# A change to a kernel

A Trainium2 kernel in raw Bass. Each change is traced through the code before it is run; then its result is given, and at the end why.

## The inputs

From the reference program:

~~~python
D_MODEL = 1024
BATCH = 1
SEQ = 256
DEPTH = 2
CHUNK = 64
EPS = 1e-6
NEG_INF = -1e30
HEAD_DIM = 64
N_Q_HEADS = 8
N_KV_HEADS = 2
Q_WIDTH = N_Q_HEADS * HEAD_DIM
KV_WIDTH = N_KV_HEADS * HEAD_DIM
WINDOW = 128
WINDOW_CHUNKS = WINDOW // CHUNK
ROPE_THETA = 500000.0
ROT_DIM = HEAD_DIM // 4
LRU_WIDTH = D_MODEL // 2
LRU_BLOCKS = 8
LRU_BLOCK = LRU_WIDTH // LRU_BLOCKS
CONV_WIDTH = 4
LRU_C = 8.0
IN_SPLITS = (Q_WIDTH, Q_WIDTH + KV_WIDTH, Q_WIDTH + 2 * KV_WIDTH, Q_WIDTH + 2 * KV_WIDTH + LRU_WIDTH)
IN_WIDTH = Q_WIDTH + 2 * KV_WIDTH + 2 * LRU_WIDTH
MIX_WIDTH = Q_WIDTH + LRU_WIDTH
SSM_GROUP = 16
SSM_GROUPS = D_MODEL // SSM_GROUP
SSM_STATE = 64
DT_MIN = 0.001
DT_MAX = 0.1
N_GROUPS = 4
EXPERTS_PER_GROUP = 4
N_EXPERTS = N_GROUPS * EXPERTS_PER_GROUP
TOP_K = 2
D_FF_EXPERT = 512
N_AB = (DEPTH + 1) // 2
N_C = DEPTH // 2
kernel_name = "hybrid_swa_rglru_s5_hmoe_block"
~~~

The reference program's inputs, by name, type and shape:

~~~text
x: float32 [1, 256, 1024]
c: float32 [1, 1024]
positions: int32 [1, 256]
ada_w: float32 [2, 1024, 6144]
ada_b: float32 [2, 6144]
norm_mix_g: float32 [2, 1024]
norm_ffn_g: float32 [2, 1024]
ab_w_in: float32 [1, 1024, 1792]
ab_sinks: float32 [1, 8]
ab_conv_w: float32 [1, 4, 512]
ab_conv_b: float32 [1, 512]
ab_gate_a_w: float32 [1, 8, 64, 64]
ab_gate_a_b: float32 [1, 512]
ab_gate_x_w: float32 [1, 8, 64, 64]
ab_gate_x_b: float32 [1, 512]
ab_lambda: float32 [1, 512]
ab_w_out: float32 [1, 1024, 1024]
s5_a_re: float32 [1, 64, 64]
s5_a_im: float32 [1, 64, 64]
s5_log_dt: float32 [1, 64]
s5_b_re: float32 [1, 64, 64, 16]
s5_b_im: float32 [1, 64, 64, 16]
s5_c_re: float32 [1, 64, 16, 64]
s5_c_im: float32 [1, 64, 16, 64]
s5_d: float32 [1, 64, 16]
s5_glu_w: float32 [1, 1024, 2048]
s5_glu_b: float32 [1, 2048]
moe_wg: float32 [2, 1024, 4]
moe_bg: float32 [2, 4]
moe_we: float32 [2, 1024, 4, 4]
moe_be: float32 [2, 4, 4]
moe_w1: float32 [2, 16, 1024, 512]
moe_w3: float32 [2, 16, 1024, 512]
moe_w2: float32 [2, 16, 512, 1024]
final_g: float32 [1024]
~~~

## The kernel

This version passes the check below. Parts that the changes do not touch are left out, as marked.

~~~python
from contextlib import ExitStack
import concourse.bass as bass
from concourse import mybir
F32 = mybir.dt.float32
I32 = mybir.dt.int32
ALU = mybir.AluOpType
ACT = mybir.ActivationFunctionType
AX = mybir.AxisListType
P = 128
D = 1024
T = 256
NB = T // P
KD = D // P
HALF = 512
CHUNK = 64
HEAD = 64
NQ, NKV = 8, 2
# ... lines 18 to 23 left out
NG, EPG = 4, 4
NR = NG + NG * EPG
FF = 512
KF = FF // P
EPS = 1e-6
SCALE = HEAD ** -0.5
ROPE_THETA = 500000.0
STATE, CH = 64, 16
# ... lines 32 to 37 left out
SLOT = 4096
ASLOTS = 2
ASLOT = 2048
N_WIN, N_WOUT, N_GLU = 4, 2, 4
PER_GROUP = 3 * EPG
N_MOE = NG * PER_GROUP
ADA_BASE = N_WIN + N_WOUT + N_MOE
GLU_BASE = ADA_BASE + 2
MOE_BASE = (N_WIN + N_WOUT, GLU_BASE + N_GLU)
ORDER = [("w1", 0), ("w3", 0), ("w1", 1), ("w3", 1), ("w2", 0), ("w1", 2), ("w3", 2), ("w2", 1),
         ("w1", 3), ("w3", 3), ("w2", 2), ("w2", 3)]
AT = {key: n for n, key in enumerate(ORDER)}
A_UNITS = 12
ADA_SLOT = (4, 5, 3, "a", 4, 5, "a", 0, 1, "a", 2, 3, "a", 0, 1, 2) + (0, 1) * 4
ADA_FIRST = 4
# ... lines 53 to 58 stand in the diff
for _name, _n in (("mix0", KD), ("ffn0", KD), ("mix1", KD), ("ffn1", KD), ("s5d", KD),
                  ("conv_w", CONV * LT), ("conv_b", LT), ("ga_b", LT), ("gx_b", LT), ("lam", LT)):
    ROWS[_name] = (_at, _n)
    _at += _n
N_ROWS = _at
WORK = 14848
# ... lines 65 to 67 left out
    def link(self, ins):
        ins.then_inc(self.sem, 1)
        self.n += 1
        self.eng.wait_ge(self.sem, self.off + self.n)
# ... lines 72 to 76 left out
def build(nc, a, out):
    ctx = ExitStack()
    with ctx:
        def sb(name, shape, dt=F32):
            return ctx.enter_context(nc.sbuf_tensor(name, shape, dt))
        sems = {}
        def S(name):
            if name not in sems:
                sems[name] = ctx.enter_context(nc.semaphore(name))
            return sems[name]
        ring = sb("ring", [P, SLOTS, SLOT])
        x = sb("x", [P, NB, D])
        xhat = sb("xhat", [P, NB, D])
        hT = sb("hT", [P, KD, T])
        yg = sb("yg", [P, NG, D])
        grow = sb("grow", [P, D])
        ident = sb("ident", [P, P])
        ones = sb("ones", [P, P])
        before = sb("before", [P, P])
        slot_no = sb("slot_no", [P, P])
        cols = sb("cols", [P, N_ROWS])
        mod = sb("mod", [P, 2, 6, KD])
        modA = sb("modA", [P, 4, KD])
# ... lines 100 to 105 stand in the diff
        rt = sb("rt", [P, 320])
        rti = sb("rti", [P, 2 + NG], I32)
        slotv = sb("slotv", [P, P])[:, :]
        condz = sb("condz", [P, KD, 64])
        sel = sb("sel", [P, 32])[:, :]
        s5c = sb("s5c", [P, 9, NQT])
        work = sb("work", [P, WORK])
        PS = ctx.enter_context(nc.psum_tensor("PS", [P, 8, HALF], F32))
        bank = [PS[:, i, :] for i in range(8)]
        def w3(off, *dims):
            n = 1
            for d in dims:
                n *= d
            v = work[:, off:off + n]
            if len(dims) == 1:
                return v
            names = " ".join("abcd"[:len(dims)])
            return v.rearrange(f"p ({names}) -> p {names}", **dict(zip("abcd", dims)))
        aslot = w3(0, KD, HALF)
        arow0 = w3(KD * HALF, HALF)
        W0 = KD * HALF + HALF
        T0 = WORK - 4 * 2 * KD * P - KD * P
# ... lines 128 to 133 stand in the diff
        kT = w3(o, NKV, T); o += NKV * T
        xr = w3(o, LT, T); o += LT * T
        xc = w3(o, LT, T); o += LT * T
# ... lines 137 to 143 left out
        assert o <= WORK - 2 * KD * P, o
# ... lines 145 to 148 left out
        assert o <= WORK, o
# ... lines 150 to 152 left out
        rot_sv = [yg[:, 0, 0:HALF], yg[:, 0, HALF:], xr_rows[:, 0:HALF], xr_rows[:, HALF:],
                  qkv[:, 0, 0:HALF], qkv[:, 1, 0:HALF], yg[:, 1, 0:HALF], yg[:, 1, HALF:]]
# ... lines 155 to 162 left out
        mixT = yg[:, 0:2, :].rearrange("p a (k t) -> p (a k) t", t=T)
        lr_r, lr_i = hT[:, 0:LT, :], hT[:, LT:2 * LT, :]
        P0 = yg[:, 2, :].rearrange("p (h n) -> p h n", n=P)
        PT = yg[:, 3, :].rearrange("p (s n) -> p s n", n=HALF)
        P1 = xhat[:, :, :].rearrange("p b n -> p (b n)").rearrange("p (h n) -> p h n", n=T)
        k2 = xhat[:, 0, 0:HALF].rearrange("p (b n) -> p b n", b=NB)
        lr_t, lr_u = xr, qT
        o = 0
        pick = w3(o, NB, EPG, P); o += NB * EPG * P
        pickW = w3(o, NB, EPG, P); o += NB * EPG * P
# ... lines 173 to 175 left out
        gfrow = w3(o, D); o += D
# ... lines 177 to 182 left out
        hg_hi = yg[:, 2:4, :].rearrange("p a (k n) -> p (a k) n", n=HALF)
        hg = [hg_lo[:, k, :] if k < 4 else hg_hi[:, k - 4, :] for k in range(KD)]
# ... lines 185 to 187 left out
        krow = rt[:, 248:248 + 9 * (NG + 1)].rearrange("p (g n) -> p g n", n=9)
        kcur = rt[:, 293:302]
# ... lines 190 to 195 stand in the diff
        lg, less, oh1 = rt[:, 0:40], rt[:, 40:80], rt[:, 100:140]
        lane = rt[:, 0:40]
        mx1, key1 = rt[:, 80:90], rt[:, 90:100]
        second = rt[:, 140:172]
        member = rt[:, 140:172]
        mx2, oh2 = rt[:, 172:180], rt[:, 180:212]
        prio = rt[:, 212:216]
        exp_g, exp_2 = rt[:, 216:224], rt[:, 224:232]
        gsum, e2nd, wt1, wt2 = (rt[:, o_:o_ + NB] for o_ in (232, 234, 236, 238))
        gt = rt[:, 240:248].rearrange("p (b e) -> p b e", b=NB)
# ... lines 206 to 213 left out
        assert o == WORK
        s5r = yg[:, 2:4, :].rearrange("p a (r n) -> p (a r) n", n=P)
        Cn = yg[:, 2:4, :].rearrange("p v (k n) -> p v k n", n=P)
        o = 0
        prods = w3(o, 6, HALF); o += 6 * HALF
        pr = [[prods[:, m, :] for m in range(4)],
              [prods[:, 4, :], prods[:, 5, :], yg[:, 0, 0:HALF], yg[:, 0, HALF:D]]]
# ... lines 221 to 228 left out
        arow1 = yg[:, 1, 0:HALF]
        fing = hT[:, 0:4, :].rearrange("p k t -> p (k t)")
        TABLES = ((2, 0, 0, 0), (2, 0, 1, 5), (2, 1, 0, 2), (2, 1, 1, 3),
# ... lines 232 to 237 left out
        arows = (arow0, arow0, arow1)
# ... lines 239 to 241 left out
        def col(name, k):
            at, n = ROWS[name]
            return cols[:, at + k:at + k + 1]
        def unit_dst(n):
            return ring[:, n % SLOTS, :]
        def ada_unit(u):
            if ADA_SLOT[u] == "a":
                return aslot
            return u3(ADA_SLOT[u])
        ada_turn = lambda u: 16 * (ADA_SLOT[:u].count(ADA_SLOT[u]) + 1)
        def loaded(eng, n, i=None):
            v = 16 * (n // SLOTS + 1)
            if n >= MOE_BASE[1] and (n - ADA_BASE) % SLOTS < 2:
                v -= 16
            eng.wait_ge(S(f"loaded{n % SLOTS}"), v if i is None else v + i * (16 * PER_GROUP // SLOTS))
# ... lines 257 to 265 stand in the diff
            return moe_v[w][L, :, e, :, :]
        block = ctx.enter_context(nc.Block())
        @block.sync
        def _(sp_):
# ... lines 270 to 273 left out
            signal = {"w1": "a_ps", "w3": "b_ps", "w2": "y_ps"}
            def free_slot(n):
# ... lines 276 to 278 left out
                if m in reader:
                    sp_.wait_ge(S(reader[m][0]), reader[m][1])
                else:
                    L = int(m >= MOE_BASE[1])
                    w, e = ORDER[(m - MOE_BASE[L]) % PER_GROUP]
                    sp_.wait_ge(S(signal[w]), 16 * L + EPG * ((m - MOE_BASE[L]) // PER_GROUP) + e + 1)
            def send(n, src, c, width):
                free_slot(n)
# ... lines 287 to 293 stand in the diff
                if earlier:
                    sp_.wait_ge(S("ada_used"), earlier[-1] + 1)
                c0 = u % A_UNITS * HALF
                sp_.dma_start(ada_unit(u), ada_v[u // A_UNITS, :, :, c0:c0 + HALF]).then_inc(
# ... lines 298 to 301 left out
            for j in range(N_WIN):
                w = min(HALF, IN_W - j * HALF)
                if j == 3:
                    send_ada(4)
                    sp_.wait_ge(S("ada_used"), 3)
# ... lines 307 to 309 left out
            for u in range(5, ADA_EARLY):
                if u == 9:
                    for j in range(N_WOUT):
                        sp_.wait_ge(S("ada_used"), 5 + j)
                        send(N_WIN + j, wout[:, :, j * HALF:(j + 1) * HALF], HALF, HALF)
                if u in slot_free:
                    sp_.wait_ge(S(slot_free[u][0]), slot_free[u][1])
                send_ada(u)
            sp_.wait_ge(S("pv_done"), 6)
            for v, name in enumerate(("s5_c_re", "s5_c_im")):
                for u in range(2):
                    sp_.dma_start(Cn[:, v, :, u * 64:(u + 1) * 64],
                                  a[name][0].rearrange("(k g) c p -> (g c) k p", k=KD)).then_inc(S("cn_in"), 16)
            for L in range(2):
                n0 = MOE_BASE[L]
                for j in ((3, 0, 1, 2, 4, 5), range(SLOTS))[L]:
                    free_slot(n0 + j)
                    if L == 0 and j < 4:
                        sp_.wait_ge(S("ada_used"), (14, 15, 16, 12)[j])
                    send_expert(L, j, 0)
                with sp_.Fori(0, NG - 1) as i:
                    for half in range(2):
                        for j in range(SLOTS):
                            w, e = ORDER[j + (0 if half == 0 else SLOTS)]
                            sp_.wait_ge(S(signal[w]), 16 * L + e + 1 + i * EPG)
# ... lines 335 to 338 left out
                sp_.wait_ge(S("over_known"), L + 1)
                n_over = sp_.value_load(rti[0:1, 0:1], min_val=0, max_val=T)
                grp = sp_.value_load(rti[0:1, 1:2], min_val=0, max_val=MAXG)
                with sp_.If(n_over > 0):
                    with sp_.Fori(0, EPG // 2) as ee:
# ... lines 344 to 351 stand in the diff
                    glu = a["s5_glu_w"][0].rearrange("(k p) n -> p k n", p=P)
                    sp_.wait_ge(S("y_ps"), 16)
                    for v in range(2):
                        sp_.wait_ge(S(f"rot_out{v}"), 16 * KD // 2)
                    for p in range(2):
                        sp_.wait_ge(S(f"rot_dve_out{p}"), 64)
                    for h in range(2):
                        sp_.dma_start(rot[:, 4 * h:4 * h + 4], rot_d[:, 4 * h:4 * h + 4]).then_inc(S(f"rot_in{h}"), 16)
# ... lines 360 to 364 left out
                    for jj, q in ((2, 1), (3, 3)):
                        sp_.wait_ge(S("q_ready"), KD // 2 if jj == 2 else KD)
                        send(GLU_BASE + jj, glu[:, :, q * HALF:(q + 1) * HALF], HALF, HALF)
            for b in range(NB):
                sp_.wait_ge(S("out_ready"), b + 1)
                sp_.dma_start(out[0, b * P:(b + 1) * P, :], xhat[:, b, :]).then_inc(S("out_stored"), 16)
            sp_.wait_ge(S("out_stored"), 16 * NB)
        @block.gpsimd
        def _(pool):
# ... lines 374 to 398 left out
            for v, name in enumerate(("ab_gate_a_w", "ab_gate_x_w")):
                src = a[name][0].rearrange("(k b) d e -> b d k e", b=2)
                for b in range(2):
                    pool.dma_start(gaw[b * 64:(b + 1) * 64, v, :, b * 64:(b + 1) * 64], src[b]).then_inc(
                        S("gaw_in"), 16)
            pool.dma_start(sink[:, :], a["ab_sinks"].to_broadcast([P, NQ])).then_inc(S("small_in"), 16)
            for L in range(2):
# ... lines 406 to 410 left out
                pool.dma_start(rb[:, L, NG:], a["moe_be"][L:L + 1].rearrange("l g e -> l (g e)").to_broadcast(
                    [P, NG * EPG])).then_inc(S("small_in"), 16)
# ... lines 413 to 517 left out
        def _(act):
# ... lines 519 to 524 left out
            names = {"mix0": a["norm_mix_g"][0:1], "ffn0": a["norm_ffn_g"][0:1],
                     "mix1": a["norm_mix_g"][1:2], "ffn1": a["norm_ffn_g"][1:2],
                     "conv_b": a["ab_conv_b"], "ga_b": a["ab_gate_a_b"], "gx_b": a["ab_gate_x_b"],
                     "lam": a["ab_lambda"]}
            for name, (at, n) in ROWS.items():
                dst = rows[at:at + n, :]
                if name == "s5d":
                    src = a["s5_d"][0].rearrange("(k g) c -> k (g c)", k=KD)
                elif name == "conv_w":
                    src = a["ab_conv_w"][0].rearrange("j (k p) -> (j k) p", p=P)
                else:
                    src = names[name][0].rearrange("(k p) -> k p", p=P)
# ... lines 537 to 542 stand in the diff
            s.activation(condz[:, :, 32], condc[:, :], ACT.Copy).then_inc(S("cond_ready"), 1)
            def norm(n):
                if n == 0:
# ... lines 546 to 549 left out
                ch.link(s.activation(xhat[:, 0, :], x[:, 0, :], ACT.Square, accum_out=stat[:, 0:1]))
                s.activation(stat[:, 4:5], stat[:, 0:1], ACT.Sqrt, scale=1.0 / D, bias=stat[:, 2:3]).then_inc(
# ... lines 552 to 554 left out
                ch.link(s.activation(xhat[:, 1, 0:HALF], x[:, 1, 0:HALF], ACT.Square, accum_out=stat[:, 1:2]))
                if n < 4:
                    act.wait_ge(S("rstd0_ready"), n + 1)
                    s.activation(xhat[:, 0, :], x[:, 0, :], ACT.Copy, scale=stat[:, 6:7]).then_inc(S("xhat0_ready"), 1)
                act.wait_ge(S("var1_ready"), n + 1)
                s.activation(stat[:, 5:6], stat[:, 1:2], ACT.Sqrt, scale=1.0 / D, bias=stat[:, 3:4]).then_inc(
# ... lines 561 to 567 stand in the diff
                                 bias=mod[:, L, sec, k:k + 1]).then_inc(S("hT_act"), 1)
            def gate_row(n):
                act.wait_ge(S("grow_ps"), n + 1)
# ... lines 571 to 573 left out
                at, row = 4 if n == 0 else 2, grow if n % 2 == 0 else gfrow
                s.activation(row[:, 0:HALF], bank[at], ACT.Copy)
                s.activation(row[:, HALF:], bank[at + 1], ACT.Copy).then_inc(S("grow_ready"), 1)
            norm(0)
            act.wait_ge(S("c_ps"), 2)
# ... lines 579 to 584 stand in the diff
            rows_out(0)
            R = s5r
            act.wait_ge(S("s5_in"), 16 * 3)
# ... lines 588 to 591 left out
            ch.link(s.activation(sp[:, 1, :], sp[:, 1, :], ACT.Ln, bias=1.0))
            s.activation(sp[:, 1, :], sp[:, 1, :], ACT.Copy).then_inc(S("sp_ln"), 1)
# ... lines 594 to 598 left out
            for b in range(NB):
                act.wait_ge(S("q_ps"), b + 1)
                s.activation(qkv[:, b, 0:HALF], bank[4 + b], ACT.Copy).then_inc(S("q_evac"), 1)
            act.wait_ge(S("q_ps"), 3)
            s.activation(qT[:, :, :], PS[:, 4:6, :].rearrange("p b (j t) -> p (b j) t", j=2), ACT.Copy).then_inc(
                S("qT_ready"), 1)
            act.wait_ge(S("xr_ps"), 1)
            s.activation(xr[:, 0:2, :], bank[0].rearrange("p (j t) -> p j t", j=2), ACT.Copy).then_inc(S("xr_ready"), 1)
            def exp_scores(b):
                act.wait_ge(S("s_less_m"), b + 1)
                if b == 0:
                    s.activation(P0[0:64, :, 0:64], P0[0:64, :, 0:64], ACT.Exp, scale=SCALE)
                    s.activation(P0[64:P, :, 0:P], P0[64:P, :, 0:P], ACT.Exp, scale=SCALE)
# ... lines 612 to 614 left out
                s.activation(smx[:, 2, b * NQ:(b + 1) * NQ], smx[:, 1, b * NQ:(b + 1) * NQ], ACT.Exp,
                             scale=SCALE).then_inc(S("p_exp"), 1)
            exp_scores(0)
            act.wait_ge(S("xr_ps"), 2)
            s.activation(xr[:, 2:4, :], bank[1].rearrange("p (j t) -> p j t", j=2), ACT.Copy).then_inc(S("xr_ready"), 1)
# ... lines 620 to 623 left out
            def pT_evac(f):
# ... lines 625 to 627 left out
                s.activation(PT[:, f % 2, :], bank[6 if f % 2 == 0 else 0], ACT.Copy).then_inc(S("pT_ready"), 1)
# ... lines 629 to 631 left out
            for j in range(LT):
                s.activation(lr_r[:, j, :], PS[:, 2 + j // 2, (j % 2) * T:(j % 2 + 1) * T], ACT.Sigmoid,
                             bias=col("ga_b", j))
            for j in range(LT):
                last = s.activation(lr_i[:, j, :], PS[:, 4 + j // 2, (j % 2) * T:(j % 2 + 1) * T], ACT.Sigmoid,
                                    bias=col("gx_b", j))
# ... lines 638 to 644 left out
            s.activation(mixT[:, 0:4, P:T], bank[2].rearrange("p (i t) -> p i t", i=4), ACT.Copy).then_inc(
# ... lines 646 to 657 left out
            def table_evac(lo, hi):
                for n_ in range(lo, hi):
                    act.wait_ge(S("tab_ps"), n_ + 1)
                    src, w, hf, at = TABLES[n_]
                    blk = bank[at]
                    if n_ < 4:
                        act.wait_ge(S("h1_zero"), 1)
                        for u in range(2):
                            pr_ = slice(u * 64, u * 64 + 64)
                            dst = H1[pr_, w, hf * 4:hf * 4 + 4, :].rearrange("p k (q g c) -> p (k q) g c", g=2, c=CH)[:, :, u, :]
                            src = blk[pr_, :].rearrange("p (k g c) -> p k g c", g=2, c=CH)[:, :, u, :]
                            last = s.activation(dst, src, ACT.Copy, scale=-1.0 if w else 1.0)
                    else:
                        last = s.activation((G0, G1)[src][:, w, hf * 4:hf * 4 + 4, :], blk.rearrange("p (k n) -> p k n", n=P),
                                            ACT.Copy)
                    last.then_inc(S("tab_evac"), 1)
            def ffn(L):
# ... lines 675 to 682 left out
                    S("exp_ready"), 1)
                act.wait_ge(S("l2_ready"), L + 1)
# ... lines 685 to 693 stand in the diff
                    def silu(e):
                        act.wait_ge(S("a_ps"), e0 + e + 1)
                        s.activation(he[:, e % 2, :], bank[0], ACT.Silu).then_inc(S("sil_ready"), 1)
                    def he_t(e):
                        act.wait_ge(S("heT_ps"), e0 + e + 1)
                        s.activation(heT3 if e == 3 else heT[:, :], bank[0 if e == 3 else 2], ACT.Copy).then_inc(
                            S("heT_ready"), 1)
                    def y_out(e):
                        act.wait_ge(S("y_ps"), e0 + e + 1)
                        s.activation(yg[:, e % 2, 0:HALF], bank[0 if e == 3 else 2], ACT.Copy).then_inc(S("y_act"), 1)
# ... lines 704 to 708 left out
                    s.activation(pt(0), bank[2], ACT.Copy).then_inc(S("pt_act"), 1)
# ... lines 710 to 722 left out
                with act.If(n_over > 0):
# ... lines 724 to 728 left out
                    s.activation(pt(0), bank[2], ACT.Copy).then_inc(did, 1)
                    for e in range(EPG):
# ... lines 731 to 733 left out
                        s.activation(heT[:, :], bank[2], ACT.Copy).then_inc(did, 1)
                        act.wait_ge(S(f"over_used{L}"), SLOTS + 3 * e + 3)
                        s.activation(yg[:, 0, 0:HALF], bank[2], ACT.Copy).then_inc(did, 1)
# ... lines 737 to 753 left out
            def diagonal(k):
                if k >= 2:
                    act.wait_ge(S("y5_ps"), k - 1)
                s.activation(diagD[:, k % 2, :], ident[:, :], ACT.Copy, scale=col("s5d", k)).then_inc(
# ... lines 758 to 778 left out
            act.dma_start(fing, a["final_g"].rearrange("(o n) -> o n", o=1).to_broadcast([P, D])).then_inc(S("fg_in"), 16)
            norm(4)
        @block.vector
        def _(dve):
# ... lines 783 to 797 left out
            link(v.tensor_tensor(sel, ident[:, 0:32], ident[:, 32:64], ALU.add))
            link(v.tensor_tensor(sel, sel, ident[:, 64:96], ALU.add))
            link(v.tensor_tensor(sel, sel, ident[:, 96:P], ALU.add))
# ... lines 801 to 803 left out
            def norm(n):
                if n == 0:
                    dve.wait_ge(S("x_in"), 16)
                link(v.tensor_tensor_reduce(out=xhat[:, 1, HALF:], in0=x[:, 1, HALF:], in1=x[:, 1, HALF:], scale=1.0,
                                            scalar=0.0, op0=ALU.mult, op1=ALU.add, accum_out=stat[:, 7:8]))
                v.tensor_scalar(stat[:, 3:4], stat[:, 7:8], 1.0 / D, EPS, ALU.mult, ALU.add).then_inc(S("var1_ready"), 1)
                if n == 0:
                    first_rstd(0)
                if n == 4:
                    dve.wait_ge(S("fg_in"), 16)
                    dve.wait_ge(S("rstd0_ready"), 5)
                    v.scalar_tensor_tensor(xhat[:, 0, :], x[:, 0, :], stat[:, 6:7], fing, ALU.mult, ALU.mult).then_inc(
# ... lines 816 to 818 left out
                if n < 4:
                    v.tensor_scalar(xhat[:, 1, :], x[:, 1, :], stat[:, 7:8], None, ALU.mult).then_inc(S("xhat1_ready"), 1)
                else:
                    v.scalar_tensor_tensor(xhat[:, 1, :], x[:, 1, :], stat[:, 7:8], fing, ALU.mult, ALU.mult).then_inc(
                        S("out_ready"), 1)
            norm(0)
            dve.wait_ge(S("cols_ready"), 1)
# ... lines 826 to 831 stand in the diff
                                src.rearrange("p (c u) -> p u c", c=4),
                                units(adab[:, :, :].rearrange("p l n -> p (l n)")[:, 4 * lo:4 * hi]),
                                ALU.add).then_inc(S("mod_cols"), 1)
                dve.wait_ge(S("mod_cols"), i + 1)
            def mod_scale(n):
                L, sec = n // 2, (SC_M if n % 2 == 0 else SC_F)
# ... lines 838 to 844 stand in the diff
                    dve.wait_ge(S("xT_ps"), 4 * n + k // 2 + 1)
                    v.tensor_scalar(hT[:, k, :], bank[k // 2][:, (k % 2) * T:(k % 2 + 1) * T], modA[:, n, k:k + 1],
                                    mod[:, L, sec, k:k + 1], ALU.mult, ALU.add).then_inc(S("hT_dve"), 1)
# ... lines 848 to 850 left out
            at, n = ROWS["lam"]
            lam = cols[:, at:at + n]
# ... lines 853 to 1001 left out
            dve.wait_ge(S("rot_dve_out1"), 64)
            v.tensor_tensor(mixT[:, 4:8, :], lr_r, gate[:, :, :], ALU.mult).then_inc(S("lru_ready"), 1)
# ... lines 1004 to 1009 stand in the diff
                done = v.tensor_tensor(x[:, b, h * HALF:(h + 1) * HALF], x[:, b, h * HALF:(h + 1) * HALF], tmp, ALU.add)
                if (b, h) == (0, 1):
# ... lines 1012 to 1018 left out
            for b in range(NB):
                for h in range(2):
                    tmp = xhat[:, 1, h * HALF:(h + 1) * HALF]
# ... lines 1022 to 1024 left out
            def ffn(L):
# ... lines 1026 to 1030 left out
                for g_ in range(EPG):
                    last = v.memset(prio[:, g_:g_ + 1], float(EPG - g_))
                link(last)
                over = lambda ap, n_: ap.unsqueeze(2).to_broadcast([P, n_, EPG])
                r8 = lambda ap: ap.rearrange("p (b e) -> p b e", b=NB)
                prio_b = lambda n_: prio.unsqueeze(1).to_broadcast([P, n_, EPG])
# ... lines 1037 to 1046 left out
                group = sets_b(oh1)[:, :, 0, :]
# ... lines 1048 to 1069 left out
                v.tensor_tensor(by_bge(lane8), first, wt1.unsqueeze(2).unsqueeze(3).to_broadcast([P, NB, NG, EPG]),
                                ALU.mult)
                link(v.tensor_tensor(by_bge(oh2), by_bge(oh2), wt2.unsqueeze(2).unsqueeze(3).to_broadcast(
                    [P, NB, NG, EPG]), ALU.mult))
                link(v.tensor_tensor(oh2, oh2, lane8, ALU.add))
                link(v.tensor_tensor(by_bge(oh2), by_bge(oh2), group.unsqueeze(3).to_broadcast([P, NB, NG, EPG]),
# ... lines 1076 to 1084 left out
                def picks(k9):
                    for b in range(NB):
                        for e in range(EPG):
                            last = v.tensor_scalar(pick[:, b, e, :], slotv, k9[:, b * EPG + e:b * EPG + e + 1], None,
                                                   ALU.is_equal)
                    last.then_inc(S("pick_ready"), 1)
                def weighted(k9, sem="weight_ready"):
                    for b in range(NB):
                        for e in range(EPG):
                            last = v.tensor_scalar(pickW[:, b, e, :], slotv, k9[:, b * EPG + e:b * EPG + e + 1],
                                                   gt[:, b, e:e + 1], ALU.is_equal, ALU.mult)
                    last.then_inc(S(sem), 1)
                slots(krow[:, 0, :])
# ... lines 1098 to 1104 stand in the diff
                    gi, e0 = 4 * L + i, 16 * L + 4 * i
                    def gated(e):
                        dve.wait_ge(S("sil_ready"), 1 + e0 + e + 1)
                        dve.wait_ge(S("b_ps"), e0 + e + 1)
                        v.tensor_tensor(he[:, e % 2, :], he[:, e % 2, :], bank[1], ALU.mult).then_inc(S("he_ready"), 1)
                    def y_out(e):
                        dve.wait_ge(S("y_ps"), e0 + e + 1)
                        v.tensor_copy(yg[:, e % 2, HALF:], bank[1 if e == 3 else 3]).then_inc(S("y_dve"), 1)
# ... lines 1113 to 1133 left out
                with dve.If(n_over > 0):
# ... lines 1135 to 1141 left out
                    for e in range(EPG):
# ... lines 1143 to 1146 left out
                        v.tensor_copy(yg[:, 0, HALF:], bank[3]).then_inc(did, 1)
# ... lines 1148 to 1195 left out
            for k in range(1, KD):
                if k + 1 < KD:
                    products(k + 1)
                dve.wait_ge(S("sum_ready"), k)
                scans(k)
# ... lines 1201 to 1206 stand in the diff
                dve.wait_ge(S("grow_ready"), 3)
                link(v.tensor_tensor(q_a[:, m, :], q_a[:, m, :], grow[:, h * HALF:(h + 1) * HALF], ALU.mult))
# ... lines 1209 to 1212 left out
        def _(pe):
            mm = nc.tensor.matmul
            PE_ONLY = bass.OrderedEngineSet([pe.engine])
            def tr(dst, src, n=P):
                return nc.tensor.transpose(dst, src, ident[0:n, 0:n])
# ... lines 1218 to 1221 left out
            tr(bank[2][:, 0:KD], crow, KD).then_inc(S("c_ps"), 1)
# ... lines 1223 to 1226 left out
            def keep_busy(at, n):
                for _ in range(n):
                    mm(bank[at], ident[:, :], condz[:, :, :].rearrange("p k n -> p (k n)"), start=True, stop=True)
            def ada(lo, hi):
                for u in range(lo, hi):
# ... lines 1232 to 1238 left out
                    for k in range(KD):
                        j = k % 4
                        last = mm(bank[7][32 * j:32 * j + 32, :], condz[:, k, 32 - r:64 - r], ada_unit(u)[:, k, :],
                                  start=any(first) and k < 4, stop=any(final) and k >= 4)
                    last.then_inc(S("ada_used"), 1)
            def ada_cols(i):
                pe.wait_ge(S("ada_rows"), i + 1)
                lo, hi = BATCHES[i]
                n, r = hi - lo, lo % ADA_EARLY
# ... lines 1248 to 1253 stand in the diff
                    pe.wait_ge(S(f"xhat{b}_ready"), n + 1)
                    for c in range(4):
                        for kk in range(2):
                            last = tr(bank[c][:, kk * T + b * P:kk * T + (b + 1) * P],
                                      xhat[:, b, (2 * c + kk) * P:(2 * c + kk + 1) * P])
# ... lines 1259 to 1263 left out
            def gate_row(n):
                L, sec = n // 2, (G_M if n % 2 == 0 else G_F)
                pe.wait_ge(S("mod_cols"), (2, 2, 3, 3)[n])
                at = 4 if n == 0 else 2
                for k in range(KD):
                    last = mm(bank[at + k // 4][:, (k % 4) * P:(k % 4 + 1) * P], bcol(mod[:, L, sec, k:k + 1]),
                              ident[:, :], start=True, stop=True)
# ... lines 1271 to 1278 stand in the diff
            keep_busy(6, 3)
            ada(ADA_FIRST - 1, ADA_FIRST)
            ada_cols(0)
            loaded(pe, 0)
            for b in range(NB):
                for k in range(KD):
                    if b == 0:
                        pe.wait_ge(S(("hT_act", "hT_dve")[k // 2 % 2]), k // 4 * 2 + k % 2 + 1)
                    last = mm(bank[4 + b], hT[:, k, b * P:(b + 1) * P], u3(0)[:, k, :], start=k == 0, stop=k == KD - 1)
                last.then_inc(S("q_ps"), 1)
            loaded(pe, 1)
            for b in range(NB):
                for k in range(KD):
                    last = mm(bank[6][:, b * 256:(b + 1) * 256], hT[:, k, b * P:(b + 1) * P], u3(1)[:, k, 0:256],
# ... lines 1293 to 1296 left out
            for m, r in enumerate((4, 8, 9, 10, 11, 5, 6, 12, 13)):
                last = tr(bank[3][:, m * NQT:(m + 1) * NQT], s5r[0:NQT, r, :], NQT)
            last.then_inc(S("s5_cols_ps"), 1)
            def feature_tile(dst, at):
                w = u3(at // HALF)[:, :, at % HALF:at % HALF + P]
                for k in range(KD):
                    last = mm(dst, w[:, k, :], hT[:, k, :], start=k == 0, stop=k == KD - 1)
# ... lines 1304 to 1319 left out
            def scores(b):
                n_k = P * (b + 1)
                for i in range(4):
                    for r in range(2):
                        h = 2 * i + r
                        if b == 0:
                            dst = PS[:, 4 + r, i * P:(i + 1) * P]
                        else:
                            dst = PS[:, (4, 2)[r] + i // 2, (i % 2) * T:(i % 2 + 1) * T]
# ... lines 1329 to 1380 left out
            def weigh(f):
# ... lines 1382 to 1385 left out
                for m, (hh, kb) in enumerate(part):
                    r, i = hh // 4, hh % 4
                    h = 2 * i + r
                    at = (NQ + NKV) * HEAD + (h // 4) * HEAD
# ... lines 1390 to 1418 left out
            def turn_tables(lo, hi):
                for n_ in range(lo, hi):
                    src, w, hf, at = TABLES[n_]
# ... lines 1422 to 1429 left out
                    for kk in range(4):
                        last = tr(bank[at][:, kk * P:(kk + 1) * P], (G0, G1, Cn)[src][:, w, hf * 4 + kk, :])
                    last.then_inc(S("tab_ps"), 1)
            pe.wait_ge(S("x_new"), 1)
            def product_up(dst, e, w, narrow, block_in=None):
                for k in range(KD):
                    if block_in is not None:
                        block_in(k)
                    if narrow:
                        for u in range(2):
                            last = mm(dst[64 * u:64 * u + 64, 0:256], hg[k][:, e * P:e * P + 64],
                                      w[:, k, 256 * u:256 * u + 256], start=k == 0, stop=k == KD - 1)
                    else:
                        last = mm(dst, hg[k][:, e * P:(e + 1) * P], w[:, k, :], start=k == 0, stop=k == KD - 1)
# ... lines 1444 to 1450 stand in the diff
                if narrow:
                    steps = [(h, c4) for c4 in range(KF) for h in range(2)]
                for h, c4 in steps:
                    at = (c4 % 2) * P + (c4 // 2) * 64 if narrow else c4 * P
                    dst = bank[to + h][64 * h:64 * h + 64, :] if narrow else bank[to + h]
                    last = mm(dst, left[:, at:at + (64 if narrow else P)], w[:, c4, h * HALF:(h + 1) * HALF],
                              start=c4 == 0, stop=c4 == KF - 1)
# ... lines 1458 to 1465 stand in the diff
                for e in range(EPG):
                    for b in range(NB):
                        last = tr(bank[2 + e // 2][:, (e % 2) * T + b * P:(e % 2) * T + (b + 1) * P], pickW[:, b, e, :])
                return last
            def scatter(e, at, narrow):
                for b in range(NB):
                    for h in range(2):
                        pp = slice(64 * h, 64 * h + 64) if narrow else slice(0, P)
                        last = mm(acc[2 * b + h], pickT[pp, e, b * P:(b + 1) * P], yg[pp, at, h * HALF:(h + 1) * HALF],
                                  start=False, stop=False)
                return last
            def ffn(L):
                n = 2 * L + 1
                n0 = MOE_BASE[L]
# ... lines 1480 to 1483 left out
                for k in range(KD):
                    pe.wait_ge(S(("hT_act", "hT_dve")[k // 2 % 2]), 4 * n + k // 4 * 2 + k % 2 + 1)
                    j = k % 4
                    at = (L * KD + k) * NR
                    last = mm(bank[6][32 * j:32 * j + 32, 0:T], wr_f[:, at:at + 32], hT[:, k, :], start=k < 4, stop=k >= 4)
# ... lines 1489 to 1516 left out
                with pe.Fori(0, NG) as i:
# ... lines 1518 to 1533 left out
                    def up(e, narrow):
# ... lines 1535 to 1539 left out
                        for w, sem, last_reader, bk in (("w1", "a_ps", "sil_ready", 0), ("w3", "b_ps", "he_ready", 1)):
# ... lines 1541 to 1544 left out
                            product_up(bank[bk], e, u3(n0 + j), narrow, hg_in if e == 0 and bk == 0 else None).then_inc(S(sem), 1)
# ... lines 1546 to 1564 left out
                    def group(narrow):
# ... lines 1566 to 1596 left out
                def overflow():
# ... lines 1598 to 1607 left out
                    for e in range(EPG):
                        for j in range(2):
                            q = (e % 2) * 3 + j
                            pe.wait_ge(S(f"over_in{L}_{q}"), 16 * (e // 2 + 1))
                            product_up(bank[j], e, u3(q), False).then_inc(S(f"over_used{L}"), 1)
# ... lines 1613 to 1617 left out
                        product_down(u3(q, D), False).then_inc(S(f"over_used{L}"), 1)
# ... lines 1619 to 1667 left out
            def outputs(k):
                m = k % 2
                dst = bank[4]
# ... lines 1671 to 1754 left out
~~~

## The check

Each version is built for the chip and then run in the instruction-level simulator with its race detector on. The run must end, and the outputs must be finite and agree with the reference within bounds. A version can fail by a data race, a semaphore race, a deadlock, NaN or inf, wrong values, a read of memory that it has not written, or a refusal by the build. The simulator fills memory that was never written with NaN and refuses most reads of bytes that still belong to an earlier tile. The race detector takes semaphore waits and drains, with what follows from them, as order. Queue order serves between TensorE's matmuls and transposes, except in the row-tile case below; on another engine it does not order a compute instruction's write after an earlier compute instruction's read, whatever the distance. It also counts as data races, when nothing orders them, two engines on one PSUM bank and 32-partition quadrant, reads included; two matmuls from different row tiles of one tiling mode into one bank and quadrant; and two Pool instructions in which different Q7 cores both read or both write the same 16 partitions, the cores being counted from each operand's start partition. A wait on an engine's compute instruction covers its earlier compute instructions. Most reads of SBUF or PSUM bytes last written under another tensor's name are refused, padding included.

## Change 1, to the kernel above

~~~diff
--- before.py
+++ after.py
@@ -53,6 +53,8 @@
 ADA_EARLY = 16
 ADA_ALL = 24
 SH_M, SC_M, G_M, SH_F, SC_F, G_F = range(6)
+MODA_AT = (1, 2, 3, 5)
+MODX_AT = (4, 6)
 PRIMED = dict.fromkeys(('he_ready', 'y_dve', 'heT_ready', 'y_act', 'sil_ready'), 1)
 ROWS = {}
 _at = 0
@@ -100,6 +102,7 @@
         adab = sb("adab", [P, 2, 6 * KD])
         stat = sb("stat", [P, 8])
         condc = sb("condc", [P, KD])
+        mod4 = sb("mod4", [P, 2, 2, KD])
         wr_f = sb("wr_f", [P, 2 * KD * NR + 12])
         wr_sb = wr_f[:, 0:2 * KD * NR].rearrange("p (l k n) -> p l k n", l=2, k=KD)
         rb = sb("rb", [P, 2, NR])
@@ -128,6 +131,7 @@
         rows = yg[0:N_ROWS, 0, 0:P]
         crow = yg[0:KD, 0, P:2 * P]
         brow = yg[0:6 * KD, 1, 0:2 * P].rearrange("r (l p) -> r l p", l=2)
+        row4 = yg[0:12, 0, HALF:D]
         o = W0
         qkv = w3(o, NB, 768); o += NB * 768
         qT = w3(o, 4, T); o += 4 * T
@@ -190,6 +194,8 @@
         most = rt[:, 302:306]
         worst = rt[:, 306:308]
         warm = rt[:, 319:320]
+        gain4 = (w3(WORK - 8, KD), rt[:, 308:316])
+        by_c = lambda ap: ap.rearrange("p (m c) -> p c m", c=4)
         by_bge = lambda ap: ap.rearrange("p (b g e) -> p b g e", b=NB, g=NG)
         sets10 = lambda ap: ap.rearrange("p (s e) -> p s e", e=EPG)
         sets_b = lambda ap: ap.rearrange("p (b s e) -> p b s e", b=NB, e=EPG)
@@ -257,9 +263,9 @@
         def u3(n, c=HALF):
             return ring[:, n % SLOTS, :].rearrange("p (k c) -> p k c", c=c)
         ada_v = a["ada_w"].rearrange("l (k p) n -> l p k n", p=P)
-        w1_v = a["moe_w1"].rearrange("l e (k p) f -> l p e k f", p=P)
-        w3_v = a["moe_w3"].rearrange("l e (k p) f -> l p e k f", p=P)
-        w2_v = a["moe_w2"].rearrange("l e (k p) n -> l p e k n", p=P)
+        w1_v = a["moe_w1"].rearrange("l e (h p c) f -> l p e h (c f)", h=2, c=4)
+        w3_v = a["moe_w3"].rearrange("l e (h p c) f -> l p e h (c f)", h=2, c=4)
+        w2_v = a["moe_w2"].rearrange("l e (u p c) n -> l p e u (c n)", u=2, c=2)
         moe_v = {"w1": w1_v, "w3": w3_v, "w2": w2_v}
         MAXG = NG - 1
         def moe_src(L, w, e):
@@ -287,7 +293,7 @@
                 sp_.dma_start(u3(n, c)[:, :, 0:width], src).then_inc(S(f"loaded{n % SLOTS}"), 16)
             def send_expert(L, j, group):
                 w, e = ORDER[j]
-                sp_.dma_start(u3(MOE_BASE[L] + j, D if w == "w2" else FF), moe_src(L, w, group * EPG + e)).then_inc(
+                sp_.dma_start(u3(MOE_BASE[L] + j, SLOT // 2), moe_src(L, w, group * EPG + e)).then_inc(
                     S(f"loaded{(MOE_BASE[L] + j) % SLOTS}"), 16)
             def send_ada(u):
                 earlier = [m for m in range(u) if ADA_SLOT[m] == ADA_SLOT[u]]
@@ -344,8 +350,7 @@
                         for j in range(SLOTS):
                             w = ("w1", "w3", "w2")[j % 3]
                             sp_.wait_ge(S(f"over_used{L}"), ee * SLOTS + (j + 1))
-                            cw = D if w == "w2" else FF
-                            sp_.dma_start(u3(j, cw), moe_src(L, w, grp * EPG + ee * 2 + j // 3)).then_inc(
+                            sp_.dma_start(u3(j, SLOT // 2), moe_src(L, w, grp * EPG + ee * 2 + j // 3)).then_inc(
                                 S(f"over_in{L}_{j}"), 16)
                     sp_.wait_ge(S(f"over_used{L}"), SLOTS + 3 * EPG)
                 if L == 0:
@@ -537,6 +542,10 @@
                 act.dma_start(dst, src).then_inc(S("rows_in"), 16)
             for L in range(2):
                 act.dma_start(brow[:, L, :], a["ada_b"][L].rearrange("(r p) -> r p", p=P)).then_inc(S("rows_in"), 16)
+                act.dma_start(row4[4 * L:4 * L + 4, :], a["ada_b"][L, SH_F * D:G_F * D].rearrange(
+                    "(r n) -> r n", n=HALF)).then_inc(S("rows_in"), 16)
+                act.dma_start(row4[8 + 2 * L:10 + 2 * L, :], a["norm_ffn_g"][L].rearrange("(r n) -> r n", n=HALF)).then_inc(
+                    S("rows_in"), 16)
             act.wait_ge(S("c_ps"), 1)
             ch.link(s.activation(condc[:, :], bank[2][:, 0:KD], ACT.Silu))
             act.wait_ge(S("pool_order"), 1)
@@ -561,7 +570,7 @@
                     S("std_ready"), 1)
             def modulate(n):
                 L, sec = n // 2, (SH_M if n % 2 == 0 else SH_F)
-                act.wait_ge(S("modA_ready"), n + 1)
+                act.wait_ge(S("modA_ready"), MODA_AT[n])
                 for k in (0, 1, 4, 5):
                     act.wait_ge(S("xT_ps"), 4 * n + k // 2 + 1)
                     s.activation(hT[:, k, :], bank[k // 2][:, (k % 2) * T:(k % 2 + 1) * T], ACT.Identity, scale=modA[:, n, k:k + 1],
@@ -579,6 +588,11 @@
             ch.link(s.activation(cols[:, :], bank[4][:, 0:N_ROWS], ACT.Copy))
             s.activation(adab[:, :, :], bank[5][:, 0:12 * KD].rearrange("p (l n) -> p l n", l=2), ACT.Copy).then_inc(
                 S("cols_ready"), 1)
+            row4_t = bank[5][:, P:P + 48].rearrange("p (c n) -> p c n", c=4)
+            s.activation(by_c(mod4[:, :, :, :].rearrange("p l s k -> p (l s k)")), row4_t[:, :, 0:8], ACT.Copy)
+            for L in range(2):
+                last = s.activation(by_c(gain4[L]), row4_t[:, :, 8 + 2 * L:10 + 2 * L], ACT.Copy)
+            last.then_inc(S("cols_ready"), 1)
             def rows_out(i):
                 act.wait_ge(S("ada_used"), BATCHES[i][1])
                 s.activation(arows[i], bank[7], ACT.Copy).then_inc(S("ada_rows"), 1)
@@ -685,9 +699,10 @@
                 s.activation(exp_2, mx2, ACT.Exp).then_inc(S("exp_ready"), 1)
                 if L == 0:
                     table_evac(0, 4)
+                act.wait_ge(S("modA_ready"), MODX_AT[L])
                 def hg_evac(k, at):
-                    return s.activation(hg[k], bank[at], ACT.Identity, scale=modA[:, n, k:k + 1],
-                                        bias=mod[:, L, SH_F, k:k + 1])
+                    return s.activation(hg[k], bank[at], ACT.Identity, scale=mod4[:, L, 1, k:k + 1],
+                                        bias=mod4[:, L, 0, k:k + 1])
                 pt = lambda m: pickT[:, 2 * m:2 * m + 2, :].rearrange("p e t -> p (e t)")
                 with act.Fori(0, NG) as i:
                     gi, e0 = 4 * L + i, 16 * L + 4 * i
@@ -826,6 +841,10 @@
             def mod_evac(i):
                 lo, hi = BATCHES[i]
                 dve.wait_ge(S("ada_cols_ps"), i + 1)
+                if i:
+                    dve.wait_ge(S("cols_ready"), 2)
+                    m4 = by_c(mod4[:, i - 1, :, :].rearrange("p s k -> p (s k)"))
+                    v.tensor_tensor(m4, bank[7][:, P:P + 16].rearrange("p (c m) -> p c m", c=4), m4, ALU.add)
                 src = bank[6 if i == 0 else 7][:, 0:4 * (hi - lo)]
                 units = lambda ap: ap.rearrange("p (u c) -> p u c", c=4)
                 v.tensor_tensor(units(mod[:, :, :, :].rearrange("p l s k -> p (l s k)")[:, 4 * lo:4 * hi]),
@@ -838,7 +857,11 @@
                 at = ROWS[("mix0", "ffn0", "mix1", "ffn1")[n]][0]
                 v.scalar_tensor_tensor(modA[:, n, :], mod[:, L, sec, :], 1.0, cols[:, at:at + KD],
                                        ALU.add, ALU.mult).then_inc(S("modA_ready"), 1)
-                dve.wait_ge(S("modA_ready"), n + 1)
+                dve.wait_ge(S("modA_ready"), MODA_AT[n])
+            def mod_experts(L):
+                v.scalar_tensor_tensor(mod4[:, L, 1, :], mod4[:, L, 1, :], 1.0, gain4[L], ALU.add, ALU.mult).then_inc(
+                    S("modA_ready"), 1)
+                dve.wait_ge(S("modA_ready"), MODX_AT[L])
             def modulate(n):
                 L, sec = n // 2, (SH_M if n % 2 == 0 else SH_F)
                 for k in (2, 3, 6, 7):
@@ -1004,6 +1027,7 @@
             mod_evac(1)
             mod_scale(1)
             mod_scale(2)
+            mod_experts(0)
             def add_rows(r, b, h, tmp):
                 if (b, h) == (1, 1):
                     first_rstd(r)
@@ -1098,7 +1122,7 @@
                 picks(krow[:, 0, :])
                 link(v.tensor_copy(kcur, krow[:, 0, :]))
                 def hg_evac(k, at):
-                    return v.tensor_scalar(hg[k], bank[at], modA[:, n, k:k + 1], mod[:, L, SH_F, k:k + 1], ALU.mult, ALU.add)
+                    return v.tensor_scalar(hg[k], bank[at], mod4[:, L, 1, k:k + 1], mod4[:, L, 0, k:k + 1], ALU.mult, ALU.add)
                 pt = lambda m: pickT[:, 2 * m:2 * m + 2, :].rearrange("p e t -> p (e t)")
                 with dve.Fori(0, NG) as i:
                     ch.enter(i, 2)
@@ -1201,6 +1225,7 @@
                 turned(k)
             mod_evac(2)
             mod_scale(3)
+            mod_experts(1)
             for m, (h, b) in enumerate(GLU_PAIRS):
                 dve.wait_ge(S("glu_sig"), m + 1)
                 link(v.tensor_tensor(q_a[:, m, :], q_a[:, m, :], bank[GLU_BANK[m][0]], ALU.mult))
@@ -1248,6 +1273,11 @@
                 for c4 in range(4):
                     last = mm(bank[6 if i == 0 else 7][:, c4 * n:(c4 + 1) * n], arows[i][:, c4 * P:(c4 + 1) * P],
                               sel[:, r:r + n], start=True, stop=True)
+                if i:
+                    f = r + 2
+                    for c in range(4):
+                        last = mm(bank[7][:, P + 4 * c:P + 4 * c + 4], arows[i][:, c::4], sel[:, f:f + 4], start=True,
+                                  stop=True)
                 last.then_inc(S("ada_cols_ps"), 1)
             def turn_x(n):
                 for b in range(NB):
@@ -1271,8 +1301,10 @@
                 last.then_inc(S("grow_ps"), 1)
             ada(0, 2)
             turn_x(0)
-            pe.wait_ge(S("rows_in"), 16 * (len(ROWS) + 2))
+            pe.wait_ge(S("rows_in"), 16 * (len(ROWS) + 6))
             tr(bank[4][:, 0:N_ROWS], rows, N_ROWS)
+            for c in range(4):
+                tr(bank[5][:, P + 12 * c:P + 12 * c + 12], row4[:, c::4], 12)
             tr(bank[5][:, 0:6 * KD], brow[:, 0, :], 6 * KD)
             tr(bank[5][:, 6 * KD:12 * KD], brow[:, 1, :], 6 * KD).then_inc(S("c_ps"), 1)
             ada(2, ADA_FIRST - 1)
@@ -1444,7 +1476,8 @@
                 return last
             def turn_he(src, narrow, dst=2):
                 for c4 in range(2 if narrow else 4):
-                    last = tr(bank[dst][:, c4 * P:(c4 + 1) * P], src[:, c4 * P:(c4 + 1) * P])
+                    f = c4 // 2 * 2 * P
+                    last = tr(bank[dst][:, c4 * P:(c4 + 1) * P], src[:, f + c4 % 2:f + 2 * P:2])
                 return last
             def product_down(w, narrow, left=heT, to=2):
                 steps = [(h, c4) for h in range(2) for c4 in range(KF)]
@@ -1458,8 +1491,9 @@
                 return last
             def gather_block(k, narrow, at):
                 n_s = 64 if narrow else P
+                f = k // 4 * HALF
                 for b in range(NB):
-                    last = mm(bank[at].rearrange("p (e n) -> p e n", n=P)[:, :, 0:n_s], xhat[:, b, k * P:(k + 1) * P],
+                    last = mm(bank[at].rearrange("p (e n) -> p e n", n=P)[:, :, 0:n_s], xhat[:, b, f + k % 4:f + HALF:4],
                               pick[:, b, :, 0:n_s], start=b == 0, stop=b == NB - 1)
                 return last
             def turn_weights():
~~~

### Trace

1. Hunks in order.
 - Constants: MODA_AT (1,2,3,5) and MODX_AT (4,6), new targets for `modA_ready`.
 - New SBUF tensor `mod4` [P,2,2,8], 128 bytes per partition.
 - `row4 = yg[0:12, 0, HALF:D]`.
 - `gain4`: the last 8 words of `work`, and `rt[:, 308:316]`. `by_c` is a view.
 - w1/w3/w2 DRAM views are regrouped. `send_expert` and the overflow load use `u3(.., 2048)`.
 - ACT: four more DMAs on `rows_in`, `modulate` waits MODA_AT, three copies from bank 5, a second `cols_ready`, and expert evacuation through `mod4`.
 - DVE: `mod_evac` adds bank 7 columns 128:144, `mod_experts` is new, and `hg_evac` uses `mod4`.
 - PE: four small matmuls in `ada_cols`, four transposes of `row4`, `rows_in` target +6, strided `turn_he` and `gather_block`.

2. Space. In words: ring 6*4096=24576 (slot numbers run 0 to 5), x, xhat and hT 6144, yg 4096, grow 1024, four squares 512, giving 36352. The cols rows are 40+16+16=72. mod 96, modA 32, adab 96, stat 8, condc 8, mod4 32, wr_f 332, rb 40 bring 37068. rt 320, rti 6, slotv 128, condz 512, sel 32 bring 38066. s5c is 9*NQT; 4096 states over 128 give NQT=32, so 288; work is 14848. The sum is 53202 words = 212808 bytes. The Trainium skill (SBUF) gives about 208 KiB usable. The margin is narrow. Rounding each tensor up to 32 bytes adds 24, which still fits.

3. w1/w3 order. Row d = 512h+4p+c lands at partition p, block h, offset c*512+f. Seen as `u3(n, 512)`, block k=4h+c. `gather_block` takes `xhat[:, b, f + k % 4:f + HALF:4]`, f=512*(k//4). k=0: columns 0,4,..,508. k=5: 513,517,..,1021. k=7: 515..1023. Each has 128 columns, and column 4p+c+512h meets the same weight row. The shapes agree: source [128,2,2048], destination [128,2,2048].

4. w2 order. Row 256u+2p+c lands in block 2u+c of `u3(q, D)`. `turn_he` wide: c4=0 takes 0,2,..,254; c4=3 has f=256 and takes 257,..,511; 128 each. These agree. Narrow: partitions 64u.. hold hidden 256u+j. c4=0,1 takes j=2p+c4 and puts u at columns 64u. `product_down` reads `(c4 % 2) * P + (c4 // 2) * 64`, so c4=3 reads column 128+64 with weight rows 256+2p+1. That matches too. Output columns n are not permuted, so scatter needs no change.

5. `row4` load. `a["ada_b"][L, 3072:5120]` is 2048 words, four rows of 512 (shift h0, h1, scale h0, h1) at 4L. The FFN gain fills rows 8+2L and 9+2L. Twelve rows in all, so none is read unwritten. `rows_in` receives 10+2+4=16 DMAs, and PE waits 16*(10+6). Counts agree.
 Does it overlap other early inputs? rows use columns 0:128, crow 128:256, brow sits in yg row 1. No. `rot_sv[1]` names the same bytes. Its first write is in left-out lines, so its wait cannot be checked; `rot_sv[0]` already overlaps rows.

6. Transposes. `tr(bank[5][:, P + 12 * c:...], row4[:, c::4], 12)`: input [12,128], output [128,12], columns 128 to 175. adab uses 0:96. Each transpose stands alone, so cleared has_written bits do no harm. All start at partition 0, so no second row tile of one mode is used. They precede the `c_ps` increment, and the Trainium skill (TensorE) says matmuls complete in program order, so `c_ps` 2 covers them.

7. ACT evacuation. `row4_t` is (c, n). `by_c` on `mod4` gives (c, m), m=4l+2s+h, index 4m+c = 16l+8s+4h+c. Row n=4L+2s+h equals m. Both sides are [P,4,8]; the gains are [P,4,2] and reach index 4h+c. PSUM reads and SBUF fp32 writes are legal for ACT.
 Does PE overwrite bank 5 too soon? Its next printed writer is q for b=1, after the b=0 loop waits on `hT_act` up to 4. Those increments come from ACT after these copies. Covered.

8. `ada_cols`. The BATCHES line is left out. With ADA_FIRST=4, ADA_EARLY=16, ADA_ALL=24 and `rows_out` in three parts, the ranges are 4..16 and 16..24. i=1: r=4, f=6, units 6..9, which are SH_F and SC_F of layer 0. i=2: r=0, f=2, units 18..21, which are units 6..9 of layer 1. `sel` column f adds the four stripes. Outputs are [128,4] at 128+4c, clear of 0:48. Column m=2s+h, feature 512h+4p+c: the same order as `m4`.

9. `mod_evac`. It waits `ada_cols_ps` and then `cols_ready` 2, whose increment follows all ACT writes to `mod4` and both gains. The add has one PSUM input and an in-place SBUF input with identical pattern. The later `mod_cols` increment covers this read of bank 7 and this write, so whatever waits for `mod_cols` before reusing bank 7 covers the new read as well. i=0 skips the block, so the first pass cannot stall on `cols_ready` 2. DVE's first `wait_ge(S("cols_ready"), 1)` still names the first increment, after the cols and adab copies.

10. `modA_ready`. DVE order: mod_scale(0)=1, mod_scale(1)=2, mod_scale(2)=3, mod_experts(0)=4, mod_scale(3)=5, mod_experts(1)=6. ACT modulate waits 1,2,3,5 and its expert part 4,6. All are reached before DVE enters the matching ffn, so no cycle shows. `mod_experts` computes (1+scale)*gain, the formula of `mod_scale`; its input add was finished at `wait_ge(S("mod_cols"), i + 1)`. DVE's own later reads stand behind `dve.wait_ge(S("modA_ready"), MODX_AT[L])`.

11. Survival of `gain4[1]`. `rt` names end at worst 306:308, and warm is 319. 308:316 touches no printed name. It must last through ffn(0), and no printed line writes it.

12. Survival of `gain4[0]`, words 14840..14847. It is written early and read at `mod_experts(0)` after attention. The attention layout asserts `o <= WORK - 2 * KD * P`, so something occupies the last 2048 words in that period. A following layout asserts `o <= WORK`, and the table layout asserts `o == WORK`. `table_evac(0, 4)` runs in ffn, after the read. Who fills the tail earlier is left out. An overwrite there would give wrong gains or a race. The printed lines show none; this stays open.

13. Weighing. The permutations of weights, tokens, hidden units, shift, scale and gain agree at every index tried; counts and waits agree; the space fits narrowly. The riskiest new access is `gain4[0]` at the end of `work`. Its write-to-read order is closed by `dve.wait_ge(S("cols_ready"), 2)`, though its survival rests on left-out lines. If it failed, a race or wrong values would be expected. The printed lines point to a pass.

Verdict before the run: it passes the check (chance of passing: 72 in 100).

### Result

The version passed the check. It also gave the right result on a Trainium2 chip.

## Why change 1 passed

A near version failed with a data race:

~~~text
PsumBankConflict: PSUM bank conflict (core 0): PE WRITE(PS) and the earlier DVE READ(PS) both use PSUM bank 7, partitions 0-31, and nothing orders them: the earlier instruction is DVE instruction #514 and engine PE is only synchronized with DVE instructions through #512.
Prior Instruction I-2177 : DVE TensorTensor wait:S[cols_ready]>=2 out=[dt.float32@mod4_set+16:[[32, 128], [1, 4], [4, 4]]] in=[dt.float32@PS_set+3712:[[4096, 128], [1, 16]], dt.float32@mod4_set+16:[[32, 128], [1, 4], [4, 4]]] op=AluOpType.add  update:S[dve_order]++1
[cut]
~~~

From that version to this one:

~~~diff
--- before.py
+++ after.py
@@ -842,4 +842,8 @@
                 lo, hi = BATCHES[i]
                 dve.wait_ge(S("ada_cols_ps"), i + 1)
+                if i:
+                    dve.wait_ge(S("cols_ready"), 2)
+                    m4 = by_c(mod4[:, i - 1, :, :].rearrange("p s k -> p (s k)"))
+                    v.tensor_tensor(m4, bank[7][:, P:P + 16].rearrange("p (c m) -> p c m", c=4), m4, ALU.add)
                 src = bank[6 if i == 0 else 7][:, 0:4 * (hi - lo)]
                 units = lambda ap: ap.rearrange("p (u c) -> p u c", c=4)
@@ -856,7 +860,4 @@
                 dve.wait_ge(S("modA_ready"), MODA_AT[n])
             def mod_experts(L):
-                dve.wait_ge(S("cols_ready"), 2)
-                m4 = by_c(mod4[:, L, :, :].rearrange("p s k -> p (s k)"))
-                link(v.tensor_tensor(m4, bank[7][:, P:P + 16].rearrange("p (c m) -> p c m", c=4), m4, ALU.add))
                 v.scalar_tensor_tensor(mod4[:, L, 1, :], mod4[:, L, 1, :], 1.0, gain4[L], ALU.add, ALU.mult).then_inc(
                     S("modA_ready"), 1)
~~~

The easiest place to break is DVE's new read of bank 7, `bank[7][:, P:P + 16]`. PE writes that bank again later, so PE must learn that the read has ended.

In the near version the add stood in `mod_experts`, after the `mod_cols` increment and after `mod_scale`. `link` orders it for DVE alone, and `modA_ready` is awaited in print by ACT and DVE only. The message shows this add: input `PS_set+3712` is 7*512+128, and `mod4_set+16` is the second half, so it is the call `mod_experts(1)`. It is DVE #514, while PE is synchronized through #512. #512 is likely the `mod_cols` add, with `mod_scale(3)` between them. `gate_row` waits `(2, 2, 3, 3)[n]` on `mod_cols`. PE's conflicting write is cut from the message.

This version issues the add inside `mod_evac`, ahead of the add that ends `.then_inc(S("mod_cols"), 1)`. The task's rule is that a wait on an engine's compute instruction covers its earlier compute instructions. A PE wait for that count therefore covers the bank 7 read, and `dve.wait_ge(S("mod_cols"), i + 1)` also covers the write of `mod4` that `mod_experts` reads. The Trainium skill's page on PSUM says that two engines on one bank and quadrant at the same time raise a hardware error. The near version on a chip is not run.

The trace in hindsight. Step 9 decided it: the later `mod_cols` increment "covers this read of bank 7 and this write". Recounted: 53202 words, 212808 bytes; 16 DMAs on `rows_in`; `modA_ready` 1 to 6. The slot count and NQT in step 2, the BATCHES ranges in step 8 and the tail occupants in step 12 rested on left-out lines or inference. Step 13 ranked `gain4[0]` as the riskiest access, though the near run broke on bank 7. The result settles step 12's doubt for this test: `gain4[0]` keeps usable values until `mod_experts(0)`. It also settles the unseen first write of `rot_sv[1]` in step 5.

To carry over. When a change adds a second read of a PSUM bank, check that it is issued before the increment by which the bank's next writer is released; a semaphore that only the reader's own engine awaits does not protect it.
